# A change to a kernel

A Trainium2 kernel in raw Bass. Each change is traced through the code before it is run; then its result is given, and at the end why.

## The inputs

From the reference program:

~~~python
D_MODEL = 1024
BATCH = 1
SEQ = 256
DEPTH = 2
GRID_W = 64
CTX_LEN = 256
RET_HEADS = 4
RET_DK = 128
RET_DV = 256
RET_CHUNK = 128
RET_GAMMA_EXP0 = 5
NA_HEADS = 8
NA_DH = 64
NA_KH_MAX = 8
NA_KW = 16
FOU_GROUPS = 4
FOU_DG = 128
N_BRANCH = 3
D_FF = 2816
ROPE_BASE = 10000.0
LN_EPS = 1e-6
RET_QK_W = RET_HEADS * RET_DK
RET_V_W = RET_HEADS * RET_DV
NA_W = NA_HEADS * NA_DH
FOU_W = FOU_GROUPS * FOU_DG
SPLIT_SIZES = (RET_QK_W, RET_QK_W, RET_V_W, RET_V_W, NA_W, NA_W, NA_W, FOU_W, N_BRANCH * D_MODEL)
SPLIT_POINTS = tuple(sum(SPLIT_SIZES[:i + 1]) for i in range(len(SPLIT_SIZES) - 1))
D_IN = sum(SPLIT_SIZES)
DEEPNORM_ALPHA = (2 * DEPTH) ** 0.25
DEEPNORM_BETA = (8 * DEPTH) ** -0.25
kernel_name = 'hybrid_retention_natten_fnet_prefix_trunk'
~~~

The reference program's inputs, by name, type and shape:

~~~text
x: float32 [1, 256, 1024]
c: float32 [1, 1024]
ctx: float32 [1, 256, 1024]
c_ctx: float32 [1024]
ada_w: float32 [2, 1024, 9216]
ada_b: float32 [2, 9216]
ln_w: float32 [2, 3, 1024]
ln_b: float32 [2, 3, 1024]
ffa_w1: float32 [2, 1024, 2816]
ffa_w3: float32 [2, 1024, 2816]
ffa_w2: float32 [2, 2816, 1024]
mix_w_in: float32 [2, 1024, 8192]
ret_decay_logit: float32 [2, 2, 4]
ret_gn_w: float32 [2, 1024]
ret_gn_b: float32 [2, 1024]
ret_w_out: float32 [2, 1024, 1024]
na_rpb: float32 [2, 8, 15, 31]
na_w_out: float32 [2, 512, 1024]
fou_w_out: float32 [2, 512, 1024]
mix_w_o: float32 [2, 1024, 1024]
ffb_w1: float32 [2, 1024, 2816]
ffb_w3: float32 [2, 1024, 2816]
ffb_w2: float32 [2, 2816, 1024]
~~~

## The kernel

This version passes the check below. Parts that the changes do not touch are left out, as marked.

~~~python
import itertools
from contextlib import ExitStack
import concourse.bass as bass
from concourse import mybir
F32 = mybir.dt.float32
F32R = mybir.dt.float32r
ALU = mybir.AluOpType
ACT = mybir.ActivationFunctionType
AXX = mybir.AxisListType.X
P = 128
D = 1024
KD = D // P
SEQ = CTX = 256
TOK = SEQ + CTX
NT = TOK // P
LT = SEQ // P
DEPTH = 2
FF = 2816
# ... lines 19 to 24 stand in the diff
NH, DH = 8, 64
FG = 4
RPB_R, RPB_C = 15, 31
TAB = 128
QC, WC = 16, 32
NQ = GRID_W // QC
WIN = tuple(min(max(QC * j - 8, 0), GRID_W - WC) for j in range(NQ))
LOCAL = WC * ROWS
EPS = 1e-6
ALPHA = float((2 * DEPTH) ** 0.25)
C_RQ, C_RK, C_RV, C_RG = 0, 512, 1024, 2048
C_NQ, C_NK, C_NV, C_FU, C_GT = 3072, 3584, 4096, 4608, 5120
RING = 4
TAIL = RING
UN = 1024
SUBS = 3 * DEPTH
AR = 2
HEAD = 7
FFN_ADA = (0,) * HEAD + (2, 2, 2, 2, 0) * 3 + (0,) * HEAD
GATE_STEP = (12, 12)
LAST_ADA = (1,) * KD + (0,) * (KF - KD)
N_FIRST = KD
def ffn_steps(i):
    if i == SUBS - 1:
        return [(p, 0, SEQ) for p in range(KF)]
    return ([(p, 0, SEQ) for p in range(HEAD)] + [(p, 0, TOK) for p in range(HEAD, KF)] +
            [(p, SEQ, TOK) for p in range(HEAD)])
SWAP_AT = (9, 10, 14, 15, 16, 17, 18, 19)
ROPE_AT = (10, 11, 15, 16, 17, 18, 19, 19)
def ret_steps(l):
    first = [(r, 0, SEQ) for r in (*range(KD), *range(12, 16), *range(8, 12))]
    return first + [(r, SEQ, TOK) for r in ((*range(KD), *range(12, 16)) if l < DEPTH - 1 else ())] + [(r, SEQ, TOK) for r in range(8, 12)]
def ret_slots(l):
    out, j = [], 0
    for n, (r, lo, hi) in enumerate(ret_steps(l)):
        out.append(("unit", n, r, lo, hi))
        for _ in range(ROPE_AT.count(n)):
            out.append(("rope", j, ret_steps(l)[KD + j][0] - KD))
            j += 1
    return out
def plan():
# ... lines 66 to 71 left out
    for l in range(DEPTH):
# ... lines 73 to 77 left out
        put(("fu", l), 4)
# ... lines 79 to 86 left out
def trunk(nc, io, out):
# ... lines 88 to 90 left out
    with ctx:
        def sem(name):
            return ctx.enter_context(nc.semaphore(name))
        def sb(name, shape, dt=F32, scope=ctx):
            return scope.enter_context(nc.sbuf_tensor(name, shape, dt))
        ps = ctx.enter_context(nc.psum_tensor("ps", [P, 8, 512], F32))
# ... lines 97 to 124 left out
        acc = sb("acc", [P, 2, D])
        gateB = sb("gateB", [P, 2, D])
        gbias = sb("gbias", [P, D])
        crow = gbias[0:KD, 0:2 * P].rearrange("k (a p) -> k a p", a=2)
        class Scope(ExitStack):
            tag = ""
        with Scope() as s:
            lnw, lnb = sb("lnw", [P, D], scope=s), sb("lnb", [P, D], scope=s)
            tA, tB = sb("tA", [P, 2, D], scope=s), sb("tB", [P, 2, D], scope=s)
            adarow = tA[0:72, 1, 0:2 * P].rearrange("p (l c) -> p l c", l=DEPTH)
            pad = tA[0:NH * RPB_R, 0, 0:DEPTH * TAB].rearrange("p (l c) -> p l c", l=DEPTH)
        with Scope() as s:
            acch = sb("acch", [P, 2, D], F32R, scope=s)
            sb("before_accl", [P, 2, D], scope=s)
            accl = sb("accl", [P, 2, D], F32R, scope=s)
        with Scope() as s:
            rv = sb("rv", [P, NT, RH * DV], scope=s)
            dist = sb("dist", [P, 4, 2, SEQ], scope=s)
        with Scope() as s:
            fu = sb("fu", [P, FG, TOK], scope=s)
            fA = sb("fA", [P, 2, 2, 2 * P], scope=s)
            ft = sb("ft", [P, 2, SEQ], scope=s)
            fq = sb("fq", [P, 2, FN], scope=s)
        with Scope() as s:
            nk = sb("nk", [P, 4, TOK], scope=s)
            nv = sb("nv", [P, NQ + LT, 4 * P], scope=s)
        with Scope() as s:
            oh = sb("oh", [P, KD, TOK], F32R, scope=s)
            sg = sb("sg", [P, 3, TOK], scope=s)
        sb("low", [P, 6, D])
        with Scope() as ffn:
            g = sb("g", [P, KF, TOK], scope=ffn)
            sgf = sb("sgf", [P, 2, TOK], scope=ffn)
            stage_f = (sb("stage_h_f", [P, TAIL, SEQ], F32R, scope=ffn), sb("stage_l_f", [P, TAIL, SEQ], F32R, scope=ffn))
        with Scope() as mix:
            rgz = sb("rgz", [P, KD, TOK], scope=mix)
            with Scope() as s:
                kq = sb("kq", [P, 8, TOK], scope=s)
                dec = sb("dec", [P, 2, 4, SEQ], scope=s)
                dec2 = sb("dec2", [P, 2, SEQ], scope=s)
# ... lines 165 to 171 stand in the diff
                wo_x = sb("wo_x", [P, RING, 2, UN], F32R, scope=s)
            fh = sb("fh", [P, FG, TOK], F32R, scope=mix)
            fl = sb("fl", [P, FG, TOK], F32R, scope=mix)
            with Scope() as s:
                nq = sb("nq", [P, 2, NH // 2, NQ, P], scope=s)
            ah = sb("ah", [P, FG, TOK], F32R, scope=mix)
            al = sb("al", [P, FG, TOK], F32R, scope=mix)
            with Scope() as s:
                bias = sb("bias", [P, 4, ROWS, NQ * WC], scope=s)
                prob = sb("prob", [P, 4, TOK], scope=s)
                probT = sb("probT", [P, 2, TOK], scope=s)
            with Scope() as s:
                ol = sb("ol", [P, KD, TOK], F32R, scope=s)
        tab = nc.dram_tensor("rpb_table", [DEPTH, NH * RPB_R, QC, NQ * WC], F32).ap()
        loaded = [sem(f"loaded{i}") for i in range(RING)]
        w_rounded, w_split, unit_done = sem("w_rounded"), sem("w_split"), sem("unit_done")
        c_in, ident_in, const_in, pad_zero, pad_in, tab_in, dist_in, dft_in, adab_in = [
            sem(n) for n in ("c_in", "ident_in", "const_in", "pad_zero", "pad_in", "tab_in", "dist_in", "dft_in", "adab_in")]
        x_in, ctx_in, tables_set, c_turned, c_sig, c_silu = [sem(n) for n in ("x_in", "ctx_in", "tables_set", "c_turned", "c_sig", "c_silu")]
        scale_copied, shift_turned, shift_taken, shift_ctx = [sem(n) for n in ("scale_copied", "shift_turned", "shift_taken", "shift_ctx")]
        lg_abs, lg_exp, lg_ready = sem("lg_abs"), sem("lg_exp"), sem("lg_ready")
        ada_loaded = [sem(f"ada_loaded{i}") for i in range(AR)]
        ada_step, adab_turned, adab_copied, adab_ready = [sem(n) for n in ("ada_step", "adab_turned", "adab_copied", "adab_ready")]
        acc_hi, acc_lo, mean_ready = sem("acc_hi"), sem("acc_lo"), sem("mean_ready")
        gbias_in, first_mm, ada_mm, mod_taken, gate_ready, mods_ready = [sem(n) for n in ("gbias_in", "first_mm", "ada_mm", "mod_taken", "gate_ready", "mods_ready")]
        y_tile, ln_in, post_stat, post_rstd, x_ready = [sem(n) for n in ("y_tile", "ln_in", "post_stat", "post_rstd", "x_ready")]
        pre_stat, pre_rstd, pre_norm, h_turned, h_mod, h_hi, h_lo = [
            sem(n) for n in ("pre_stat", "pre_rstd", "pre_norm", "h_turned", "h_mod", "h_hi", "h_lo")]
        k_hi, k_lo, h_mod_act = sem("k_hi"), sem("k_lo"), sem("h_mod_act")
        y_half, h_mod_vec, slot_free = sem("y_half"), sem("h_mod_vec"), sem("slot_free")
        ff_sig, ff_gate, ff_mul = sem("ff_sig"), sem("ff_gate"), sem("ff_mul")
        stage_hi, stage_lo = sem("stage_hi"), sem("stage_lo")
        in_copied, rv_copied, nv_copied = sem("in_copied"), sem("rv_copied"), sem("nv_copied")
        rg_sig, rg_silu = sem("rg_sig"), sem("rg_silu")
        rope_swapped, rope_done = sem("rope_swapped"), sem("rope_done")
# ... lines 207 to 213 stand in the diff
            sem(n) for n in ("n_score", "n_max", "n_exp", "n_norm", "n_turn", "n_turnc", "n_out", "n_hi", "n_lo")]
        o_hi, o_lo = sem("o_hi"), sem("o_lo")
        g_sig, g_sum = sem("g_sig"), sem("g_sum")
        dve_step, pool_step = sem("dve_step"), sem("pool_step")
        stored = sem("stored")
        def tiles(i):
            return NT if i < SUBS - 2 else LT
        def htiles(i):
            return NT if i < SUBS - 1 else LT
        def post0(i):
            return sum(tiles(j) for j in range(i))
        def pre0(i):
            return sum(htiles(j) for j in range(i))
        def both(i):
            return tiles(i) == NT
        VEC_TILES = [(0, 1), (2, 1), (5, 1)]
        EDGE = (0, SUBS - 1)
        K_HALF = KD // 2
        def edge_halves(i, t):
            return LT * EDGE.index(i) + t + 1
        def act_modulated(i, t):
            return sum((j, k) not in VEC_TILES for j in range(i + 1) for k in range(htiles(j)) if (j, k) <= (i, t))
        def vec_modulated(i, t):
            return VEC_TILES.index((i, t)) + 1
        def eps_vec(which, i, t):
            return (i >= SUBS - 2 and t < LT) if which == 0 else (i, t) in VEC_TILES
        def y_tiles(i):
            return i + (1 if i > 1 else 0)
        def wo_late(u):
            for l in range(DEPTH):
                j = u - AT["wo", l] - RING
                if 0 <= j < RING:
                    return j
            return None
        def w_home(u):
            j = wo_late(u)
            if j is None:
                return wh[:, u % RING], wl[:, u % RING]
            j = (j + 2) % RING
# ... lines 253 to 287 left out
        f_items = [[(gr, s) for gr in range(FG) for s in range(2 if l < DEPTH - 1 else 1)] for l in range(DEPTH)]
# ... lines 289 to 292 left out
        f0 = [0, len(f_items[0])]
# ... lines 294 to 346 left out
        def _(sp):
# ... lines 348 to 407 left out
            def mixer(l):
# ... lines 409 to 416 left out
                for j in range(4):
                    unit(AT["fu", l] + j, rows(win, C_FU + j * P, P))
# ... lines 419 to 460 left out
        def _(act):
            A = nc.scalar
            def rounded(u):
# ... lines 464 to 468 left out
                A.activation(w_home(u)[0], raw[:, s, :], ACT.Copy).then_inc(w_rounded, 1)
            def normalise(i, t):
# ... lines 471 to 473 left out
                A.activation(tB[:, t % 2], x[:, t], ACT.Identity, scale=mv[:, 1, t, 2:3],
                             bias=mv[:, 1, t, 3:4]).then_inc(pre_norm, 1)
            def modulated(i, t, ks):
# ... lines 477 to 483 left out
                for k in ks:
                    ins = A.activation(tB[:, t % 2, k * P:(k + 1) * P], y[:, k], ACT.Identity, scale=modT[:, i % 2, 1, k, s:s + 1],
# ... lines 486 to 492 left out
            def high_half(i, t, half, done):
                ks = slice(half * K_HALF, (half + 1) * K_HALF)
                A.activation(hh[:, ks, t * P:(t + 1) * P], tB[:, t % 2].rearrange("p (k n) -> p k n", k=KD)[:, ks],
                             ACT.Copy).then_inc(done, 1)
            def high(i, t):
                if (i, t) in VEC_TILES:
                    act.wait_ge(h_mod_vec, vec_modulated(i, t))
                A.activation(hh[:, :, t * P:(t + 1) * P], tB[:, t % 2].rearrange("p (k n) -> p k n", k=KD),
                             ACT.Copy).then_inc(h_hi, 1)
            def stage(i, u, src, n, q):
# ... lines 503 to 512 left out
                A.activation(sh_[:, q % slots(i)], src[:, k0, half * SEQ:(half + 1) * SEQ], ACT.Copy).then_inc(stage_hi, 1)
# ... lines 514 to 527 left out
            def begin(i, u):
# ... lines 529 to 532 left out
                if i == 0:
                    normalise(i, 0)
                    act.wait_ge(unit_done, N_FIRST)
                    A.copy(gateB[0:2, 0], ps[0:2, 0:2].rearrange("p a n -> p (a n)")).then_inc(scale_copied, 1)
# ... lines 537 to 570 left out
            def ffn(i):
                u, m = AT["w13", i], ff0(i)
                B, steps = in_banks(i), ffn_steps(i)
                for q, (p, lo, hi) in enumerate(steps):
# ... lines 575 to 582 left out
                    A.activation(sgf[:, j, lo:hi], ps[:, B[2 * j], lo:hi], ACT.Sigmoid).then_inc(ff_sig, 1)
# ... lines 584 to 587 left out
                    if q == GATE_STEP[i + 1 < SUBS] - 1:
                        if i == 0:
                            A.activation(meanr[:], mean256[:], ACT.Copy).then_inc(mean_ready, 1)
                        for st in range(streams(i)):
                            act.wait_ge(ada_step, ada_ops[ada0(i) + KD] - streams(i) + st + 1)
                            A.activation(acch[:, st], acc[:, st], ACT.Copy).then_inc(acc_hi, 1)
                    rounded(v + 5)
                down(i, AT["w2", i], g, KF)
            def tables(q):
# ... lines 597 to 603 left out
                elif q == HEAD + 7 + DEPTH:
                    act.wait_ge(const_in, 16 * N_CONST)
                    A.activation(small[:, 0], lgt[:], ACT.Abs).then_inc(lg_abs, 1)
                    act.wait_ge(lg_abs, 1)
                    A.activation(small[:, 1], small[:, 0], ACT.Exp, scale=-1.0).then_inc(lg_exp, 1)
# ... lines 609 to 616 left out
            def decay(l, h):
# ... lines 618 to 621 left out
                A.activation(dec[:, h % 2, 0:2], dec[:, h % 2, 0:2], ACT.Exp)
                A.activation(dec2[:], dist[:, 2], ACT.Exp, scale=small[:, 5, f:f + 1])
                A.activation(dec[:, h % 2, 2:4], dist[:, 3], ACT.Exp, scale=small[:, 5, b:b + 1]).then_inc(dec_exp, 1)
            def retention(l):
# ... lines 626 to 629 left out
                for t, (h, s) in enumerate(items):
# ... lines 631 to 636 left out
                    A.activation(rq2[:, t % 2], y, ACT.Square).then_inc(r_sq, 1)
                    A.copy(kq[:, h::4, s * SEQ:(s + 1) * SEQ], y).then_inc(r_raw, 1)
            def exponent(l, t):
# ... lines 640 to 644 left out
                A.activation(prob[:, t % 4, 0:n], ps[:, SCORE_BANKS[t % 3], 0:n], ACT.Exp, bias=nmax[:, t % 3, 1:2],
                             accum_out=nmax[:, t % 3, 2:3]).then_inc(n_exp, 1)
            def attention(l, N):
                items, b = n_items[l], n0[l]
                def high(grp):
                    act.wait_ge(n_out, b + NQ * (grp + 1))
                    for a in range(2):
                        y, o = out_blocks(ps[:, 4 + grp % 2], (ah,), items[NQ * grp], a)
                        ins = A.copy(o[0], y)
                    ins.then_inc(n_hi, 1)
                for t in range(len(items) + 5):
                    if 3 <= t < len(items) + 3:
# ... lines 657 to 662 left out
                        A.copy(o[:, :, ::-1] if items[v][1] == 0 else o, y).then_inc(n_turnc, 1)
# ... lines 664 to 667 left out
                    if t == len(items):
                        act.wait_ge(n_score, b + len(items))
                        A.copy(oh[:, 0:4, 0:N], rgz[:, 0:4, 0:N]).then_inc(o_hi, 1)
                    if t == len(items) + 4:
                        act.wait_ge(n_out, b + len(items))
                        for p in (4, 6):
                            A.copy(oh[:, p:p + 2, 0:N], rgz[:, p:p + 2, 0:N]).then_inc(o_hi, 1)
# ... lines 675 to 677 left out
            def rope_swap(l, j):
                n, quarter = KD + j, DK // 4
                t, to = kq[:, ret_steps(l)[n][0] - KD, 0:SEQ], rp[:, j % 2, j // 2]
                act.wait_ge(in_copied, 4 + in0[l] + n + 1)
                for a in range(4):
                    b = a ^ 1
                    ins = A.copy(to[a * quarter:(a + 1) * quarter], t[b * quarter:(b + 1) * quarter])
                ins.then_inc(rope_swapped, 1)
            def mixer(l):
                i, N = 3 * l + 1, mid(l)
                u = AT["ret_in", l]
                for j in range(RET[l]):
                    rounded(u + 4 + j)
                    if j in SWAP_AT:
                        rope_swap(l, SWAP_AT.index(j))
                    if j == 6:
                        normalise(i, 2)
                    if j == 7:
                        modulate(i, 2)
                    if j == 8:
                        normalise(i, 3)
                    if j == 12:
                        modulate(i, 3)
                act.wait_ge(h_lo, pre0(i + 1))
                act.dma_start(dist[:], io["k_dist"]).then_inc(dist_in, 16)
                act.dma_start(dft_d[:], io["k_dft_d"]).then_inc(dft_in, 16)
                act.dma_start(dft_n[:], io["k_dft_n"]).then_inc(dft_in, 16)
                for p in range(4):
                    act.wait_ge(in_copied, 4 + in0[l] + max(n for n, (r, a, b) in enumerate(ret_steps(l)) if r // 2 == p) + 1)
                    if p == 0:
                        act.wait_ge(rope_done, 8 * (l + 1))
                    if p >= 2:
                        act.wait_ge(rg_silu, 4 * l + p - 1)
                    A.activation(rp[:, p % 2].rearrange("p a n -> p (a n)").rearrange("p (a n) -> p a n", a=2)[:, :, 0:N],
                                 rgz[:, 2 * p:2 * p + 2, 0:N], ACT.Sigmoid).then_inc(rg_sig, 1)
                act.wait_ge(lg_ready, 1)
                decay(l, 0)
                u = AT["rv", l]
                for k in range(KD):
                    rounded(u + 4 + k)
                retention(l)
# ... lines 719 to 734 stand in the diff
                    load_bias(act, l, h)
                for j in range(8):
                    rounded(u + 4 + j)
                    if j >= 4:
                        act.wait_ge(unit_done, u + j + 1)
                        for a in range(2):
                            p0 = DH * a
                            o, y = nq[p0:p0 + DH, :, j - 4, :, DH * a:DH * a + DH], ps[p0:p0 + DH, j - 4]
                            ins = A.activation(o[:, 0].rearrange("p j (r c) -> p j c r", r=ROWS)[:, :, ::-1, ::-1],
                                               y[:, 0:SEQ].rearrange("p (j c r) -> p j c r", c=QC, r=ROWS), ACT.Copy, scale=DH ** -0.5)
                            if N > SEQ:
                                ins = A.activation(o[:, 1].rearrange("p j (r c) -> p j c r", r=ROWS),
                                                   y[:, SEQ:N].rearrange("p (j c r) -> p j c r", c=QC, r=ROWS), ACT.Copy, scale=DH ** -0.5)
                        ins.then_inc(nq_copied, 1)
                u = AT["nv", l]
                for t in range(NT):
                    act.wait_ge(*((nv_tile, (NT - 1) * l + t + 1) if t < NT - 1 else (unit_done, u + 4)))
                    A.copy(nv[:, (0, NQ - 1, NQ, NQ + 1)[t]], ps[:, t]).then_inc(nv_copied, 1)
                    if t == 1:
                        act.wait_ge(nv_copied, NT * l + 2)
                        for j, src, p0, p1, q0 in NV_PARTS:
                            act.dma_start(nv[q0:q0 + p1 - p0, j], nv[p0:p1, src]).then_inc(nv_window, 16)
                    if t == LT:
                        for v in range(AHEAD):
                            exponent(l, v)
                attention(l, N)
                u = AT["merge", l]
                def gate(v, mm, w):
                    act.wait_ge(unit_done, v + 2 * w + 1)
                    act.wait_ge(g_sum, 40 * l + 5 * mm + 2 * w + 1)
                    A.activation(sg[:, w, 0:N], ps[:, (0 if mm else 7, 2, 5)[w], 0:N], ACT.Sigmoid).then_inc(g_sig, 1)
                for mm in range(KD):
                    v = u + 5 * mm
                    rounded(v + 4)
                    gate(v, mm, 0)
                    rounded(v + 5)
                    rounded(v + 6)
                    gate(v, mm, 1)
                    if mm == KD - 1:
# ... lines 774 to 786 left out
            A.activation(c2s, ps[:, 5, 0:2 * KD].rearrange("p (a k) -> p a k", a=2), ACT.Sigmoid).then_inc(c_sig, 1)
# ... lines 788 to 860 left out
        def _(dve):
# ... lines 862 to 897 left out
            def take_mods(s, w, bank, scale):
# ... lines 899 to 902 left out
                V.scalar_tensor_tensor(out=modT[:, s % 2, w, :, 0:ns], in0=y[:, :, 0:ns], scalar=scale, in1=b, op0=ALU.mult,
# ... lines 904 to 1297 left out
            def mixer(l):
# ... lines 1299 to 1306 left out
                    bank = B[n % 4]
                    if n == 0:
                        residual(i, 3)
                    if n == 2:
                        front(i, 2)
                    if n == 5:
                        front(i, 3)
                    if n == 10:
                        rest(i, 2)
                    if n == 14:
                        rest(i, 3)
                    split(u + n + 4)
                    dst = rgz[:, r, lo:hi] if r < KD else kq[:, r - KD, lo:hi]
                    dve.wait_ge(unit_done, u + n + 1)
                    V.tensor_copy(dst, ps[:, bank, lo:hi]).then_inc(in_copied, 1)
                for p in range(4):
                    dve.wait_ge(rg_sig, 4 * l + p + 1)
                    w = rgz[:, 2 * p:2 * p + 2, 0:N]
                    V.tensor_tensor(w, w, rp[:, p % 2].rearrange("p a n -> p (a n)").rearrange("p (a n) -> p a n", a=2)[:, :, 0:N],
                                    ALU.mult).then_inc(rg_silu, 1)
                decays(l)
                u = AT["rv", l]
                for k in range(KD - TAIL):
                    split(u + 4 + k)
                for t in range(NT):
                    if t == NT - 1:
                        probs(l, 0)
                    if t < NT - 1:
                        dve.wait_ge(rv_tile, (NT - 1) * l + t + 1)
                    else:
                        dve.wait_ge(unit_done, u + KD)
                    y = ps[:, 2 * t:2 * t + 2].rearrange("p a n -> p (a n)").rearrange("p (h n) -> p h n", h=RH)
                    m = vmean[:, t % 2]
                    link(V.tensor_reduce(m, y, AXX, ALU.add))
                    link(V.tensor_scalar(m, m, 1.0 / DV, None, ALU.mult))
                    V.tensor_tensor(rv[:, t].rearrange("p (h n) -> p h n", h=RH), y,
                                    m.unsqueeze(2).broadcast_to([P, RH, DV]), ALU.subtract).then_inc(rv_copied, 1)
                retention(l)
                for j in range(4):
                    split(AT["fu", l] + 4 + j)
# ... lines 1347 to 1356 stand in the diff
                        if v >= 2:
                            dve.wait_ge(f_lo, f0[l] + v - 1)
                        even, odd = ps[:, 6 + v % 2, 0:FN], fq[:, v % 2]
                        V.tensor_tensor(ft[:, v % 2, 0:FN], even, odd, ALU.add)
                        V.tensor_tensor(ft[:, v % 2, FN:SEQ], even[:, MIRROR], odd[:, MIRROR], ALU.subtract).then_inc(f_sum, 1)
                    if t >= 2:
                        gr, s = f_items[l][t - 2]
                        dve.wait_ge(f_hi, f0[l] + t - 1)
                        V.tensor_tensor(fl[:, gr, s * SEQ:(s + 1) * SEQ], ft[:, t % 2],
                                        f(fh[:, gr, s * SEQ:(s + 1) * SEQ]), ALU.subtract).then_inc(f_lo, 1)
                u = AT["na_in", l]
                for j in range(4):
                    split(u + j + 4)
                    copy_in(nk[:, j], u + j, j)
                    ada(i, j)
                if both(i):
                    for j in range(4):
                        split(u + 4 + j + 4)
                        ada(i, 4 + j)
                else:
                    for j in range(4):
                        split(u + 4 + j + 4)
                    for j in range(4):
                        ada(i, 4 + j)
                for st in range(streams(i)):
                    take_gates(i, st, (6 - 2 * st, 7 - 2 * st))
                for t in range(AHEAD):
                    maximum(l, t)
                for n in range(KD, MERGE_ADA):
                    ada(i, n)
                attention(l, N)
                u = AT["merge", l]
                for mm in range(KD):
                    v, q = u + 5 * mm, 5 + 40 * l + 5 * mm
                    z = rgz[:, mm, 0:N]
                    def gated(w, out, bank, uu):
                        dve.wait_ge(g_sig, 3 + 24 * l + 3 * mm + w + 1)
                        dve.wait_ge(unit_done, v + uu)
                        V.tensor_tensor(out, sg[:, w, 0:N], ps[:, bank, 0:N], ALU.mult).then_inc(g_sum, 1)
                    split(v + 4)
# ... lines 1397 to 1433 left out
        def _(pe):
            T = nc.tensor
            def three(out, a, b, start, stop):
                T.matmul(out, a[0], b[0], start=start, stop=False)
                T.matmul(out, a[0], b[1], start=False, stop=False)
                return T.matmul(out, a[1], b[0], start=False, stop=stop)
            def ready(u):
                pe.wait_ge(w_split, u + 1)
            def keep_busy(bank, wide, narrow=0):
                for n in (512,) * wide + (256,) * narrow:
                    T.matmul(ps[:, bank, 0:n], ident[:], ident[:].unsqueeze(1).broadcast_to([P, n // P, P]), start=True, stop=True)
# ... lines 1445 to 1458 left out
            def edge_unit(i, u, bank, n):
# ... lines 1460 to 1462 left out
                for kt in range(KD):
# ... lines 1464 to 1466 left out
                    T.matmul(ps[:, bank, 0:n], w, hh[:, kt, 0:n], start=kt == 0, stop=False)
                    T.matmul(ps[:, bank, 0:n], w, hl[:, kt, 0:n], start=False, stop=False)
                ready(u)
                for kt in range(KD):
                    ins = T.matmul(ps[:, bank, 0:n], wl[:, s, kt * P:(kt + 1) * P], hh[:, kt, 0:n], start=False, stop=kt == KD - 1)
                ins.then_inc(unit_done, 1)
            def first(u):
                s = u % RING
                pe.wait_ge(loaded[s], 16 * (u // RING + 1))
                for h in range(2):
                    ins = T.matmul(ps[0:2, h, :], c2[:, :, u], raw[:, s, h * 512:(h + 1) * 512], start=u == 0, stop=u == KD - 1)
                ins.then_inc(unit_done, 1)
            def shift_turn(st):
# ... lines 1480 to 1482 left out
                for k in range(KD):
                    ins = T.transpose(ps[:, 6 + k // 4, (k % 4) * P:(k % 4 + 1) * P], acc[:, st, k * P:(k + 1) * P], ident[:])
                ins.then_inc(shift_turned, 1)
            def ada_gates(i, st, banks):
                pe.wait_ge(ada_step, ada_ops[ada0(i) + KD])
                for h in range(2):
                    T.matmul(ps[:, banks[h], :], mean256[:], acc[:, st, h * 512:(h + 1) * 512], start=True, stop=True).then_inc(ada_mm, 1)
            def split_gates(i, st, banks):
                pe.wait_ge(mean_ready, 1)
                pe.wait_ge(acc_lo, acc_splits(i) + st + 1)
                for h in range(2):
                    w = slice(h * 512, (h + 1) * 512)
                    T.matmul(ps[:, banks[h], :], meanr[:], acch[:, st, w], start=True, stop=False)
                    T.matmul(ps[:, banks[h], :], meanr[:], accl[:, st, w], start=False, stop=True).then_inc(ada_mm, 1)
            def ada_mods(i, w, bank):
                pe.wait_ge(ada_step, ada_ops[ada0(i) + (w + (2 if i >= 0 else 1)) * KD])
                for k in range(KD):
                    for st in range(htiles(i + 1) // LT):
                        c = 2 * (w * KD + k) + st
                        ins = T.matmul(ps[:, bank, c:c + 1], acc[:, st, k * P:(k + 1) * P], mean256[:, 0:1], start=True, stop=True)
                ins.then_inc(ada_mm, 1)
            def ada_turns(i, w):
                pe.wait_ge(ada_step, ada_ops[ada0(i) + (w + 2) * KD])
                for st in range(htiles(i + 1) // LT):
                    for k in range(KD):
                        ins = T.transpose(ps[:, free_bank(i, st) + k // 4, (k % 4) * P:(k % 4 + 1) * P], acc[:, st, k * P:(k + 1) * P], ident[:])
                ins.then_inc(ada_mm, 1)
            def mixer_turn(i, w, st):
# ... lines 1511 to 1515 left out
                for k in range(KD):
                    ins = T.transpose(ps[:, b0 + k // 4, (k % 4) * P:(k % 4 + 1) * P], acc[:, st, k * P:(k + 1) * P], ident[:])
                ins.then_inc(ada_mm, 1)
            def turn(i, t):
                b = h_bank(i, t)
                pe.wait_ge(pre_norm, pre0(i) + t + 1)
                for k in range(KD):
                    ins = T.transpose(ps[:, b + k // 4, (k % 4) * P:(k % 4 + 1) * P], tB[:, t % 2, k * P:(k + 1) * P], ident[:])
# ... lines 1524 to 1674 left out
            def ret_scores(l, t):
# ... lines 1676 to 1679 left out
                for j, kt in enumerate(range(NT) if s == 0 else range(LT, NT)):
                    ins = T.matmul(ps[:, 2 * (t % 2) + j // 2, (j % 2) * SEQ:(j % 2 + 1) * SEQ],
# ... lines 1682 to 1684 left out
            def retention(l):
                items, b = r_items[l], r0[l]
                def values(t):
# ... lines 1688 to 1692 left out
                    for a in range(2):
                        for j, kt in enumerate(kts):
# ... lines 1695 to 1697 left out
                            ins = T.matmul(ps[:, 4 + t % 2, a * SEQ:(a + 1) * SEQ], rv[:, kt, c:c + P], rp[:, t % 2, j],
                                           start=j == 0, stop=j == len(kts) - 1)
                    ins.then_inc(r_out, 1)
                def variance(t):
# ... lines 1702 to 1704 left out
                    for q in range(LT):
                        for a in range(2):
                            ins = T.matmul(ps[:, 6, q:q + 1], rq2[:, t % 2, a, q * P:(q + 1) * P], mean256[:, 0:1],
                                           start=a == 0, stop=a == 1)
                    ins.then_inc(r_var, 1)
                def spread(t):
# ... lines 1711 to 1713 left out
                    for q in range(LT):
                        ins = T.matmul(ps[:, 7, q * P:(q + 1) * P], rve[:, t % 4, q:q + 1].broadcast_to([P, P]), ident[:],
# ... lines 1716 to 1731 left out
                form_a(AT["fu", l], 0, (hh, hl), mid(l))
# ... lines 1733 to 1735 left out
                form_a(AT["fu", l] + 1, 1, (hh, hl), mid(l))
                spread(last)
            def scores(l, t):
# ... lines 1739 to 1743 left out
                if s == 0:
                    q = nq[:, 0, pr, j]
                    T.matmul(bank[:, 0:LOCAL], q, nk[:, pr, ROWS * WIN[j]:ROWS * WIN[j] + LOCAL], start=True, stop=True)
                    T.matmul(bank[:, LOCAL:LOCAL + CTX], q, nk[:, pr, SEQ:TOK], start=True, stop=True).then_inc(n_score, 1)
                else:
                    T.matmul(bank[:, 0:CTX], nq[:, 1, pr, j], nk[:, pr, SEQ:TOK], start=True, stop=True).then_inc(n_score, 1)
            def attention(l):
                items, b = n_items[l], n0[l]
                def turned(t):
# ... lines 1753 to 1755 left out
                    for j in range(key_n(items[t]) // P):
                        w = slice(j * P, (j + 1) * P)
                        ins = T.transpose(ps[:, 2 + t % 2, w], prob[:, t % 4, w], ident[:])
                    ins.then_inc(n_turn, 1)
                def values(t):
# ... lines 1761 to 1768 left out
                    for m, kt in enumerate(kts):
                        ins = T.matmul(ps[:, 4 + grp % 2, j * P:(j + 1) * P], nv[:, kt, pr * P:(pr + 1) * P], probT[:, t % 2, m * P:(m + 1) * P],
# ... lines 1771 to 1781 left out
                    if t >= 4:
                        values(t - 4)
            def mixer(l):
                i, N, src = 3 * l + 1, mid(l), (hh, hl)
                c0 = in0[l] + 1
                def inputs(u, idx, n, j0=0):
                    for j in range(j0, 4):
                        pe.wait_ge(in_copied, c0 + idx + j)
                        form_a(u + j, j, src, n)
                u = AT["ret_in", l]
                B = in_banks(i)
                pe.wait_ge(h_lo, pre0(i) + LT)
                for n, (r, lo, hi) in enumerate(ret_steps(l)):
                    if n >= 4:
                        pe.wait_ge(in_copied, c0 + 3 + n - 3)
                    if n == X_UNITS:
                        pe.wait_ge(h_lo, pre0(i + 1))
                    form_a(u + n, B[n % 4], src, hi, n0=lo)
                    if n == 7:
                        turn(i, 2)
                    if n == 11:
                        turn(i, 3)
                def rv_banks(t):
                    if t in (0, 3):
                        pe.wait_ge(in_copied, c0 + 3 + RET[l])
                def nv_banks(t):
                    pe.wait_ge(nq_copied, 4 * l + t + 1)
                def first_scores():
                    pe.wait_ge(rv_copied, NT * l + 1)
                    pe.wait_ge(rope_done, 8 * (l + 1))
                    ret_scores(l, 0)
                token_form(AT["rv", l], KD, D, rv_tile, (1, 2, 0, 3), rv_banks, {NT - 2: first_scores})
                retention(l)
                for j in range(2, 4):
                    pe.wait_ge(in_copied, c0 + RET[l] + j)
                    form_a(AT["fu", l] + j, j, src, N)
                pe.wait_ge(r_fin, r0[l] + len(r_items[l]))
                for t in range(len(f_items[l]) + 1):
                    if t < len(f_items[l]):
                        gr, s = f_items[l][t]
                        pe.wait_ge(in_copied, c0 + 3 + RET[l] + gr + 1)
                        if t >= 2:
                            pe.wait_ge(f_onec, f0[l] + t - 1)
                        else:
# ... lines 1826 to 1832 stand in the diff
                        form_a(AT["na_in", l], 0, src, TOK)
# ... lines 1834 to 1839 stand in the diff
                            for a in range(2):
                                ins = T.matmul(ps[:, 6 + v % 2, part * FN:(part + 1) * FN], fA[:, v % 2, a, part * P:(part + 1) * P],
                                               dft_n[:, a, part, :], start=a == 0, stop=a == 1)
                        ins.then_inc(f_two, 1)
                u = AT["na_in", l]
                pe.wait_ge(in_copied, c0 + 3 + RET[l] + 4)
                inputs(u, RET[l] + 4, TOK, 1)
                inputs(u + 4, RET[l] + 8, N)
                pe.wait_ge(f_lo, f0[l] + len(f_items[l]))
                def attention_ahead():
                    if both(i):
                        ada_gates(i, 1, (4, 5))
                    pe.wait_ge(nq_zero, 2 * l + 2)
                    pe.wait_ge(nv_copied, NT * l + 2)
                    for t in range(AHEAD):
                        scores(l, t)
                token_form(AT["nv", l], 4, 512, nv_tile, range(NT), nv_banks, {1: lambda: ada_gates(i, 0, (6, 7)), LT: attention_ahead})
                pe.wait_ge(gate_ready, gate_halves(i + 1))
                attention(l)
                u = AT["merge", l]
                for mm in range(KD):
                    v, sgn, smn = u + 5 * mm, 24 * l + 3 * mm, 40 * l + 5 * mm
                    pe.wait_ge(g_sig, sgn + 1)
                    if mm:
                        form_a(v, 0, src, N)
                    pe.wait_ge(g_sum, smn + 1)
                    form_a(v + 1, 1, (oh, ol), N, src_at={0: (o_lo, 3 * l + 1), 4: (o_lo, 3 * l + 2), 6: (o_lo, 3 * l + 3)} if mm == 0 else {})
                    pe.wait_ge(g_sig, sgn + 2)
                    form_a(v + 2, 2, src, N)
                    if mm == 3:
                        mixer_turn(i, 0, 0)
                    pe.wait_ge(g_sum, smn + 4)
                    if mm == 0:
                        pe.wait_ge(n_lo, g0[l] + groups[l])
                    form_a(v + 3, 3, (ah, al), N, kts=4, last=False, view=by_token)
                    form_a(v + 3, 4, (fh, fl), N, kts=4, row=4)
                    pe.wait_ge(g_sig, sgn + 3)
                    form_a(v + 4, 5, src, N)
                    if mm == 3 and htiles(i + 1) == NT:
                        mixer_turn(i, 0, 1)
# ... lines 1880 to 1882 left out
            for a in range(2):
                T.transpose(ps[:, 5, a * KD:(a + 1) * KD], crow[:, a], ident[0:KD, 0:KD]).then_inc(c_turned, 1)
            pe.wait_ge(c_silu, 1)
            for u in range(N_FIRST):
                first(u)
                if u == RING - 1:
                    pe.wait_ge(adab_in, 16 * DEPTH)
                    for l in range(DEPTH):
                        T.transpose(ps[:, 6, l * 72:(l + 1) * 72], adarow[:, l, :], ident[0:72, 0:72]).then_inc(adab_turned, 1)
                if u in (5, 6):
                    turn(0, u - 5)
            pe.wait_ge(adab_copied, 1)
            shift_turn(0)
            pe.wait_ge(scale_copied, 1)
            for k in range(KD):
                c = 2 * (KD + k)
                ins = T.transpose(ps[:, 0, c:c + 2], gateB[0:2, 0, k * P:(k + 1) * P], ident[0:2, 0:2])
            ins.then_inc(first_mm, 1)
            shift_turn(1)
            keep_busy(1, 5)
            pe.sem_inc(ada_mm, 1)
            pe.wait_ge(mods_ready, 2)
            for l in range(DEPTH):
                ffn(3 * l)
                mixer(l)
                ffn(3 * l + 2)
def constants():
    import numpy as np
    f32 = np.float32
    k = {"k_ident": np.eye(P, dtype=f32)}
    C, S = np.zeros((P, SEQ), f32), np.zeros((P, SEQ), f32)
    pos = np.arange(SEQ) % ROWS * GRID_W + np.arange(SEQ) // ROWS
    q = DK // 4
    freq = (f32(10000.0) ** (-np.arange(q, dtype=f32) / f32(q))).astype(f32)
    for half, p in enumerate((pos // GRID_W, pos % GRID_W)):
        ang = p.astype(f32)[None, :] * freq[:, None]
        for a in range(2):
            rows = slice(half * 2 * q + a * q, half * 2 * q + (a + 1) * q)
            C[rows], S[rows] = np.cos(ang), np.sin(ang)
        S[half * 2 * q:half * 2 * q + q] *= -1
# ... lines 1923 to 1929 stand in the diff
    both = np.stack([np.cos(ang) * s, -np.sin(ang) * s], 1).astype(f32)
    k["k_dft_n"] = np.ascontiguousarray(both[:, :, 0:FN].reshape(2, P, 2, FN).transpose(1, 0, 2, 3))
    tile = np.arange(NQ)
    cq = QC * tile[None] + QC - 1 - (np.arange(P) % QC)[:, None]
    first = np.clip(cq - 8, 0, GRID_W - 16)[:, :, None]
    ck = (np.array(WIN)[:, None] + np.arange(WC)[None])[None]
    inside = (ck >= first) & (ck < first + 16)
    k["k_wmask"] = np.where(inside, 0, -1e30).astype(f32).reshape(P, NQ * WC)
    key = pos.reshape(2, P).T[:, :, None].astype(f32)
    qry = pos.astype(f32)[None, None, :]
    k["k_dist"] = np.ascontiguousarray(np.stack([np.maximum(qry - key, 0), np.maximum(key - qry, 0),
                                                 qry + CTX - key, SEQ - qry + key], 1).astype(f32))
    return k
_INS = ['x', 'c', 'ctx', 'c_ctx', 'ada_w', 'ada_b', 'ln_w', 'ln_b', 'ffa_w1', 'ffa_w3', 'ffa_w2', 'mix_w_in',
        'ret_decay_logit', 'ret_gn_w', 'ret_gn_b', 'ret_w_out', 'na_rpb', 'mix_w_o',
        'ffb_w1', 'ffb_w3', 'ffb_w2']
def kernel(**inputs):
    import numpy as np
    import concourse.bacc as bacc
    from concourse.bass_utils import run_bass_kernel_spmd
    nc = bacc.Bacc("TRN2", target_bir_lowering=False, num_devices=1, dynamic_dma_scratch_size=512)
    arrays, io = {}, {}
    both = [("na_fou_w_out", np.concatenate([inputs["na_w_out"], inputs["fou_w_out"]], axis=1))]
    for name, a in [(n, inputs[n]) for n in _INS] + both + list(constants().items()):
        a = np.ascontiguousarray(a)
        arrays[f"in_{name}"] = a
        io[name] = nc.dram_tensor(f"in_{name}", a.shape, mybir.dt.from_np(a.dtype), kind="ExternalInput").ap()
    out = nc.dram_tensor("out_0", (1, SEQ, D), F32, kind="ExternalOutput").ap()
    trunk(nc, io, out)
    r = run_bass_kernel_spmd(nc, [arrays], core_ids=[0])
    return r.results[0]["out_0"]
~~~

## The check

Each version is built for the chip and then run in the instruction-level simulator with its race detector on. The run must end, and the outputs must be finite and agree with the reference within bounds. A version can fail by a data race, a semaphore race, a deadlock, NaN or inf, wrong values, a read of memory that it has not written, or a refusal by the build. The simulator fills memory that was never written with NaN and refuses most reads of bytes that still belong to an earlier tile. The race detector takes semaphore waits and drains, with what follows from them, as order. Queue order serves between TensorE's matmuls and transposes, except in the row-tile case below; on another engine it does not order a compute instruction's write after an earlier compute instruction's read, whatever the distance. It also counts as data races, when nothing orders them, two engines on one PSUM bank and 32-partition quadrant, reads included; two matmuls from different row tiles of one tiling mode into one bank and quadrant; and two Pool instructions in which different Q7 cores both read or both write the same 16 partitions, the cores being counted from each operand's start partition. A wait on an engine's compute instruction covers its earlier compute instructions. Most reads of SBUF or PSUM bytes last written under another tensor's name are refused, padding included.

## Change 1, to the kernel above

~~~diff
--- before.py
+++ after.py
@@ -19,6 +19,7 @@
 KF = FF // P
 GRID_W = 64
 ROWS = SEQ // GRID_W
+FH = P // 2
 FN = SEQ // 2 + 2
 MIRROR = slice(FN - 1, 3, -1)
 RH, DK, DV = 4, 128, 256
@@ -165,7 +166,7 @@
                 rp = sb("rp", [P, 2, 4, SEQ], scope=s)
                 rq2 = sb("rq2", [P, 2, 2, SEQ], scope=s)
                 sb("before_dft", [P, 768], scope=s)
-                dft_d = sb("dft_d", [P, 2 * P], scope=s)
+                dft_d = sb("dft_d", [P, P], scope=s)
                 dft_n = sb("dft_n", [P, 2, 2, FN], scope=s)
             with Scope() as s:
                 stage_m = (sb("stage_h_m", [P, KD, SEQ], F32R, scope=s), sb("stage_l_m", [P, KD, SEQ], F32R, scope=s))
@@ -207,7 +208,7 @@
         dec_arg, dec_exp, dec_ready = sem("dec_arg"), sem("dec_exp"), sem("dec_ready")
         rv_tile, nv_tile, r_score, r_prob, r_out, r_sq, r_raw, r_var, r_vare, r_rstd, r_spread, r_taken, r_fin = [
             sem(n) for n in ("rv_tile", "nv_tile", "r_score", "r_prob", "r_out", "r_sq", "r_raw", "r_var", "r_vare", "r_rstd", "r_spread", "r_taken", "r_fin")]
-        f_one, f_onec, f_two, f_odd, f_sum, f_hi, f_lo = [sem(n) for n in ("f_one", "f_onec", "f_two", "f_odd", "f_sum", "f_hi", "f_lo")]
+        f_one, f_zero, f_onec, f_ones, f_two, f_odd, f_sum, f_hi, f_lo = [sem(n) for n in ("f_one", "f_zero", "f_onec", "f_ones", "f_two", "f_odd", "f_sum", "f_hi", "f_lo")]
         bias_in = [sem(f"bias_in{i}") for i in range(4)]
         bias_masked, nq_zero, nv_window, nq_copied = [sem(n) for n in ("bias_masked", "nq_zero", "nv_window", "nq_copied")]
         n_score, n_max, n_exp, n_norm, n_turn, n_turnc, n_out, n_hi, n_lo = [
@@ -719,16 +720,24 @@
                 u = AT["fu", l]
                 for j in range(4):
                     rounded(u + 4 + j)
-                for t in range(len(f_items[l]) + 1):
+                for t in range(len(f_items[l]) + 2):
                     if t < len(f_items[l]):
-                        act.wait_ge(f_two, f0[l] + t + 1)
+                        act.wait_ge(f_one, f0[l] + t + 1)
                         if t >= 2:
-                            act.wait_ge(f_sum, f0[l] + t - 1)
-                        A.copy(fq[:, t % 2], ps[:, 6 + t % 2, FN:2 * FN]).then_inc(f_odd, 1)
-                    if t >= 1:
-                        gr, s = f_items[l][t - 1]
-                        act.wait_ge(f_sum, f0[l] + t)
-                        A.copy(fh[:, gr, s * SEQ:(s + 1) * SEQ], ft[:, (t - 1) % 2]).then_inc(f_hi, 1)
+                            act.wait_ge(f_two, f0[l] + t - 1)
+                        y = ps[:, 4 + t % 2, 0:2 * P].rearrange("p (a n) -> p a n", a=2)
+                        A.copy(fA[:, t % 2, :, P + 1:P + FH], y[:, :, FH + 1:P])
+                        A.activation(fA[:, t % 2, :, P + FH + 1:2 * P], y[:, :, P - 1:FH:-1], ACT.Copy, scale=-1.0).then_inc(f_ones, 1)
+                    if 1 <= t < len(f_items[l]) + 1:
+                        v = t - 1
+                        act.wait_ge(f_two, f0[l] + v + 1)
+                        if v >= 2:
+                            act.wait_ge(f_sum, f0[l] + v - 1)
+                        A.copy(fq[:, v % 2], ps[:, 6 + v % 2, FN:2 * FN]).then_inc(f_odd, 1)
+                    if t >= 2:
+                        gr, s = f_items[l][t - 2]
+                        act.wait_ge(f_sum, f0[l] + t - 1)
+                        A.copy(fh[:, gr, s * SEQ:(s + 1) * SEQ], ft[:, t % 2]).then_inc(f_hi, 1)
                 u = AT["na_in", l]
                 act.wait_ge(r_fin, r0[l] + len(r_items[l]))
                 for h in range(4):
@@ -1347,10 +1356,14 @@
                     copy_in(fu[:, j, 0:N], AT["fu", l] + j, j)
                 for t in range(len(f_items[l]) + 2):
                     if t < len(f_items[l]):
-                        dve.wait_ge(f_one, f0[l] + t + 1)
+                        dve.wait_ge(f_ones, f0[l] + t + 1)
                         if t >= 2:
                             dve.wait_ge(f_two, f0[l] + t - 1)
-                        V.tensor_copy(fA[:, t % 2], ps[:, 4 + t % 2].rearrange("p (a n) -> p a n", a=2)).then_inc(f_onec, 1)
+                        if t == 0:
+                            V.memset(fA[:, :, :, P:2 * P:FH], 0.0).then_inc(f_zero, 1)
+                        y = ps[:, 4 + t % 2, 0:2 * P].rearrange("p (a n) -> p a n", a=2)
+                        V.tensor_copy(fA[:, t % 2, :, 0:FH + 1], y[:, :, 0:FH + 1])
+                        V.tensor_copy(fA[:, t % 2, :, FH + 1:P], y[:, :, FH - 1:0:-1]).then_inc(f_onec, 1)
                     if 1 <= t < len(f_items[l]) + 1:
                         v = t - 1
                         dve.wait_ge(f_odd, f0[l] + v + 1)
@@ -1826,7 +1839,7 @@
                             pe.wait_ge(dft_in, 32 * (l + 1))
                         for a in range(2):
                             c = s * SEQ + a * P
-                            ins = T.matmul(ps[:, 4 + t % 2, a * SEQ:(a + 1) * SEQ], fu[:, gr, c:c + P], dft_d[:], start=True, stop=True)
+                            ins = T.matmul(ps[:, 4 + t % 2, a * P:(a + 1) * P], fu[:, gr, c:c + P], dft_d[:], start=True, stop=True)
                         ins.then_inc(f_one, 1)
                     if t == 1:
                         pe.wait_ge(in_copied, c0 + 3 + RET[l] + 1)
@@ -1834,6 +1847,8 @@
                     if t >= 1:
                         v = t - 1
                         pe.wait_ge(f_onec, f0[l] + v + 1)
+                        if v == 0:
+                            pe.wait_ge(f_zero, l + 1)
                         if v >= 2:
                             pe.wait_ge(f_sum, f0[l] + v - 1)
                         for part in range(2):
@@ -1923,7 +1938,7 @@
     k["k_rope_c"], k["k_rope_s"] = C, S
     d = np.arange(P)
     ang = 2 * np.pi * (np.outer(d, d) % P) / P
-    k["k_dft_d"] = np.concatenate([np.cos(ang), np.sin(ang)], 1).astype(f32)
+    k["k_dft_d"] = np.concatenate([np.cos(ang)[:, 0:FH + 1], np.sin(ang)[:, 1:FH]], 1).astype(f32)
     n = pos
     ang = 2 * np.pi * (np.outer(n, n) % SEQ) / SEQ
     s = 1 / np.sqrt(SEQ * P)
~~~

### Trace

1. Hunks in order.
 - `FH = P // 2` is 64.
 - `dft_d` shrinks from [P, 256] to [P, 128], so `dft_n` moves 512 bytes lower.
 - Semaphores `f_zero` and `f_ones` are added.
 - ACT gains two writes per item into `fA`, the sine half, read from bank 4+t%2. Its odd copy and `fh` copy sit at v=t-1 and t-2, over len+2 trips.
 - DVE waits on `f_ones`, memsets `fA` columns once per layer, and writes the cosine half in two copies.
 - PE's first-stage outputs become `a*P:(a+1)*P`, and PE waits on `f_zero`.
 - `k_dft_d` becomes cos 0..64 then sin 1..63.

2. Do the tables and slices agree? `np.cos(ang)[:, 0:FH + 1]` has 65 columns and `np.sin(ang)[:, 1:FH]` has 63, 128 in all, matching `dft_d` and its DMA. Each bank receives a=0 in 0:128 and a=1 in 128:256, and `y` views 0:256 as [P, 2, 128].
 - Cosine: `fA[..., 0:65]` takes y[0:65]. `fA[..., 65:128]` takes `y[:, :, FH - 1:0:-1]`, that is 63 down to 1, 63 elements. Column 65 needs cos(65) = cos(63), which is y[63]; column 127 takes y[1].
 - Sine: `fA[..., 129:192]` takes y[65:128], sin 1..63. `fA[..., 193:256]` takes `y[:, :, P - 1:FH:-1]`, 127 down to 65, scaled by -1. Column 193 is sin(65) = -sin(63), which is -y[127].
 - Columns 128 and 192 are sin 0 and sin 64, both zero. `P:2*P:FH` names exactly 128 and 192.
 All 256 columns are filled with the right values, and the second stage still reads `part*P:(part+1)*P` with `dft_n[:, a, part, :]`.

3. Are both halves of `fA` visible to PE? For item 0, ACT increments `f_ones` on its second write, which also covers its `A.copy`. DVE waits `f_ones >= f0+1`, memsets both slots, makes two copies, and increments `f_onec` on the last. PE waits `f_onec >= f0+1` and `f_zero >= l+1`. ACT's writes reach PE through DVE's wait. Slot 1's zero columns are set at t=0 and never overwritten by the copies, so items 1 to 7 keep them. Layer 1 (f0 = 8, 4 items) memsets again and waits for 2. No column is left with an old name.

4. Is a slot rewritten too early? At ACT t=2, slot 0 is written after `f_two >= f0+1`, so item 0's second stage has read it. At t=7 the wait is f0+6, item 5, the previous user of slot 1. DVE carries the same `f_two` wait. Closed by `act.wait_ge(f_two, f0[l] + t - 1)`.

5. Do the memset and ACT's next trip touch the same bytes? ACT at t=1 may write slot 1, columns 129..191 and 193..255, while DVE's memset writes slot 1, columns 128 and 192. Nothing orders the two. The elements are disjoint fp32 words in SBUF, so this is not access to the same memory. Only a check that widened a strided pattern to its span would object, and no printed line shows one doing so.

6. Can two engines meet in banks 4 or 5? ACT reads bank 4 for item 0 after `f_one`; DVE reads it only after `f_ones`, when ACT's second read has finished. PE rewrites bank 4 at t=2 after `f_onec >= f0+1`, which is on DVE's last read of it. While ACT reads bank 5 for item 1, DVE may still read bank 4, a different bank. The Trainium skill's PSUM page makes the conflict one of bank and quadrant, and each meeting on one bank is chained by semaphores here.

7. Banks 6 and 7: PE writes after `f_sum >= f0+v-1`, ACT copies after `f_two >= f0+v+1`, and DVE reads the even part after `f_odd`. ACT's `fq[:, v % 2]` is rewritten after `f_sum >= f0+v-1`, so its previous reader is done.

8. Does the longer chain lock? Trip by trip:
 - PE one0; ACT ones0; DVE onec0.
 - PE one1, two0; ACT ones1, odd0; DVE onec1, sum0.
 - PE t=2 needs onec0 for one2 and onec1 for two1. ACT ones2 needs two0; then odd1; then hi0 needs sum0. DVE onec2, sum1 after odd1, lo0 after hi0.
 - PE t=3: one3 needs onec1; two2 needs onec2 and sum0. DVE sum2 needs lo0.
 Last, for 8 items: PE t=8 does two7; ACT t=8 odd7 and hi6, t=9 hi7 after `f_sum >= f0+8`; DVE t=8 sum7, lo6, t=9 lo7. Totals are 8 each. DVE's first wait now falls on ACT, whose preceding `rounded(u + 4 + j)` calls depend on units issued before this PE loop. No cycle.

9. `ft`: DVE rewrites it for v after `f_lo >= f0+v-1`, and `f_lo` follows `f_hi`, so ACT's read of the older item is covered even with the copy moved to t-2.

10. ACT is a new writer over bytes of `rv`: `fu` takes 8192 bytes, so `fA` starts where `rv` tile 2 does. Is `rv` still being read? PE waits `r_fin` before the loop and its value matmuls come earlier in its queue; ACT's `f_one` wait covers them, and with them the DVE writes they waited for. Afterwards `nv` overwrites `fA` only after `nv_tile`, from PE matmuls behind the last second stage. `nk` over `fu` is written after DVE's last `f_ones`, which implies the last `f_one`.

11. The move of `dft_n`: the scope places `dft_d` at 41984 from the end of `rgz`, and `dft_n` at 42496..44576 instead of 43008..45088. That lies inside the old range of the pair. Both are loaded at the same ACT point, and PE waits `dft_in >= 32*(l+1)`. `prob` shares these bytes, but `exponent` on ACT follows the whole Fourier loop there, whose `f_two` waits cover PE's last read.

12. Operand rules: ACT and DVE read fp32 PSUM and write SBUF; reversed slices already appear as `MIRROR` and in ACT's `[::-1]` operands. The memset has three free dims at fp32. The two matmuls per bank are each complete with start and stop, so the second clearing bits, as the PSUM page describes, loses no sum.

13. Weighing: no fault was met. The riskiest new access is ACT's write of the sine half beside DVE's strided memset; bytes are disjoint, and PE's read is closed by `dve.wait_ge(f_ones, f0[l] + t + 1)` with `pe.wait_ge(f_onec, f0[l] + v + 1)` and the `f_zero` wait. The version is forecast to pass, with a small residue for the left-out lines.

Verdict before the run: it passes the check (chance of passing: 86 in 100).

### Result

The version passed the check. It also gave the right result on a Trainium2 chip.

## Why change 1 passed

A near version failed with a data race:

~~~text
PsumBankConflict: PSUM bank conflict (core 0): DVE READ(ps) and the earlier Activation READ(ps) both use PSUM bank 4, partitions 0-31, and nothing orders them: the earlier instruction is Activation instruction #395 and engine DVE is only synchronized with Activation instructions through #393.
Prior Instruction I-2445 : ACT Activation out=[dt.float32@fA_set+193:[[1024, 128], [256, 2], [1, 63]]] in=[dt.float32@ps_set+2175:[[4096, 128], [128, 2], [-1, 63]], 0, -1, 0] func=ActivationFunctionType.Copy  update:S[f_ones]++1
Current Instruction I-6690 : DVE TensorCopy out=[dt.float32@fA_set:[[1024, 128], [256, 2], [1, 65]]] in=[dt.float32@ps_set+2048:[[4096, 128], [128, 2], [1, 65]]] 
~~~

From that version to this one:

~~~diff
--- before.py
+++ after.py
@@ -1357,5 +1357,5 @@
                 for t in range(len(f_items[l]) + 2):
                     if t < len(f_items[l]):
-                        dve.wait_ge(f_one, f0[l] + t + 1)
+                        dve.wait_ge(f_ones, f0[l] + t + 1)
                         if t >= 2:
                             dve.wait_ge(f_two, f0[l] + t - 1)
@@ -1836,5 +1836,4 @@
                         if t >= 2:
                             pe.wait_ge(f_onec, f0[l] + t - 1)
-                            pe.wait_ge(f_ones, f0[l] + t - 1)
                         else:
                             pe.wait_ge(dft_in, 32 * (l + 1))
@@ -1849,5 +1848,4 @@
                         v = t - 1
                         pe.wait_ge(f_onec, f0[l] + v + 1)
-                        pe.wait_ge(f_ones, f0[l] + v + 1)
                         if v == 0:
                             pe.wait_ge(f_zero, l + 1)
~~~

The likeliest break is bank 4+t%2, which now has two readers. ACT takes the sine columns of `y`, ending with `y[:, :, P - 1:FH:-1]`, and DVE takes the cosine columns. The columns are disjoint, but the PSUM page counts a conflict per bank and 32-partition quadrant, reads against reads included.

`dve.wait_ge(f_ones, f0[l] + t + 1)` keeps them apart. `f_ones` is incremented by ACT's second instruction on the bank, and a wait on it covers the earlier `A.copy`. PE refills the bank only after `f_onec`, incremented by DVE's last read, so the chain is PE, ACT, DVE, PE.

The near version let DVE start on `f_one`, which PE increments. That released both readers at once. Its message names the pair: I-2445, the ACT read at `ps_set+2175` (2048+127, the negated sine copy), and I-6690, the DVE read at `ps_set+2048`, both in bank 4. DVE was synchronized with ACT through #393 only, while the read is #395.

The values also hold: 65 cosine and 63 sine columns, their mirrors and the two zero columns fill all 256.

The trace in hindsight. Step 6 decided it: DVE reads the bank only after ACT's second read. The near version's message confirms that this wait is needed.

Recounted: 41984, 42496 and 44576 in step 11, the 8192 bytes of `fu` in step 10, and the last-trip totals of 8 in step 8 all hold.

Step 8 rests partly on unseen lines for the `rounded` calls, and step 10 for the waits of the retention matmuls ("the DVE writes they waited for").

Step 5's open doubt is settled for the checker: the strided memset beside ACT's write to slot 1 raised no race. The skill pages give no rule against disjoint SBUF words, and the version was right on the chip.

To carry over. When a change splits the evacuation of one PSUM bank between ACT and DVE in the same 32-partition quadrant, check that the second reader's wait covers the first reader's last instruction and not only the matmul, even where both only read disjoint columns.
